# A change to a kernel

A Trainium2 kernel in Tile. Each change is traced through the code before it is run; then its result is given, and at the end why.

## The inputs

From the reference program:

~~~python
D_MODEL = 1024
BATCH = 1
SEQ = 512
DEPTH = 1
N_MEM = 256
EPS = 1e-6
GLA_HEADS = 4
GLA_DK = D_MODEL // (2 * GLA_HEADS)
GLA_DV = D_MODEL // GLA_HEADS
GLA_RANK = 16
GLA_GATE_NORM = 16.0
GLA_CHUNK = 64
DSA_HEADS = 8
DSA_KV_HEADS = 2
DSA_HD = D_MODEL // DSA_HEADS
IDX_HEADS = 8
IDX_DIM = 64
TOPK_MAX = 256
Q_BLOCK = 128
REL_BUCKETS = 32
REL_MAX_DIST = 128
X_HEADS = 4
X_HD = D_MODEL // X_HEADS
N_BRANCH = 3
SPLIT_SIZES = (
    GLA_HEADS * GLA_DK,
    GLA_HEADS * GLA_DK,
    GLA_HEADS * GLA_DV,
    GLA_RANK,
    GLA_HEADS * GLA_DV,
    DSA_HEADS * DSA_HD,
    DSA_KV_HEADS * DSA_HD,
    DSA_KV_HEADS * DSA_HD,
    IDX_HEADS * IDX_DIM,
    IDX_DIM,
    IDX_HEADS,
    DSA_HEADS * DSA_HD,
    X_HEADS * X_HD,
    X_HEADS * X_HD,
    N_BRANCH * D_MODEL,
)
W_IN_COLS = 11352
kernel_name = "hybrid_gla_dsa_memxattn_gated_merge"
_drawn_inputs = setup_inputs
def setup_inputs(seed: int = 0) -> dict:
    key = jax.random.key(seed)
    ks = jax.random.split(key, 16)
    D = D_MODEL
    def w(k, shape, fan_in):
        return jax.random.normal(k, shape, jnp.float32) * (fan_in ** -0.5)
    def gain(k, shape):
        return 1.0 + 0.05 * jax.random.normal(k, shape, jnp.float32)
    return {
        "x": jax.random.normal(ks[0], (BATCH, SEQ, D), jnp.float32),
        "mem": jax.random.normal(ks[1], (BATCH, N_MEM, D), jnp.float32),
        "g_pre": gain(ks[2], (DEPTH, D)),
        "g_post": gain(ks[3], (DEPTH, D)),
        "g_mem": gain(ks[4], (DEPTH, D)),
        "w_in": w(ks[5], (DEPTH, D, W_IN_COLS), D),
        "w_gla_a_up": w(ks[6], (DEPTH, GLA_RANK, GLA_HEADS * GLA_DK), GLA_RANK),
        "b_gla_a": 0.1 * jax.random.normal(ks[7], (DEPTH, GLA_HEADS * GLA_DK), jnp.float32),
        "g_gla": gain(ks[8], (DEPTH, GLA_DV)),
        "rel_bias": 0.5 * jax.random.normal(ks[9], (REL_BUCKETS, DSA_HEADS), jnp.float32),
        "w_mem_kv": w(ks[10], (DEPTH, D, 2 * X_HEADS * X_HD), D),
        "w_gla_out": w(ks[11], (DEPTH, GLA_HEADS * GLA_DV, D), GLA_HEADS * GLA_DV),
        "w_dsa_out": w(ks[12], (DEPTH, DSA_HEADS * DSA_HD, D), DSA_HEADS * DSA_HD),
        "w_x_out": w(ks[13], (DEPTH, X_HEADS * X_HD, D), X_HEADS * X_HD),
        "w_o": w(ks[14], (DEPTH, D, D), D),
    }
def setup_inputs(seed=0):
    import zlib
    import numpy as np
    out = dict(_drawn_inputs(seed))
    spreads = {}
    factors = {'g_mem': 8.0, 'w_gla_a_up': 5.002, 'b_gla_a': 8.0, 'g_gla': 8.0, 'rel_bias': 6.899}
    for name, (base, spread) in spreads.items():
        noise = np.random.default_rng([zlib.crc32(name.encode()), seed]).standard_normal(out[name].shape)
        drawn = base * np.exp(spread * noise) if base else spread * noise
        out[name] = __import__('jax').numpy.asarray(drawn.astype(out[name].dtype))
    for name, factor in factors.items():
        out[name] = (out[name] * factor).astype(out[name].dtype)
    return out
~~~

## The kernel

This version passes the check below. Parts that the changes do not touch are left out, as marked.

~~~python
import math
from contextlib import ExitStack
import numpy as np
import concourse.bass as bass
import concourse.tile as tile
from concourse import mybir
from concourse._compat import with_exitstack
F32 = mybir.dt.float32
F32R = mybir.dt.float32r
U8 = mybir.dt.uint8
AF = mybir.ActivationFunctionType
OP = mybir.AluOpType
AX = mybir.AxisListType
D = 1024
T = 512
M = 256
KT = 8
EPS = 1e-6
FMAX = 3.4028234663852886e38
FILL = -3.0e38
OFF = {}
_o = 0
# ... lines 23 to 27 left out
PAIRS = []
def _pair(name, a, b):
    PAIRS.append((name, a, b))
# ... lines 31 to 42 left out
NORMAL = ("gv", "dv")
PIDX = {n: i for i, (n, _, _) in enumerate(PAIRS)}
@with_exitstack
def trunk(ctx, tc, x, x_t, mem, w_in, w_c, w_kv, w_out, w_o, cols, g_mem, g_post, w_up, rel, onehot, out):
    nc = tc.nc
    pe, act, dve, pool, sp = nc.tensor, nc.scalar, nc.vector, nc.gpsimd, nc.sync
    const = ctx.enter_context(tc.tile_pool(name="const", bufs=1))
    keep = ctx.enter_context(tc.tile_pool(name="keep", bufs=1))
    wp = ctx.enter_context(tc.tile_pool(name="wp", bufs=1))
    wk = ctx.enter_context(tc.tile_pool(name="wk", bufs=1))
    sm = ctx.enter_context(tc.tile_pool(name="sm", bufs=24))
    ps = ctx.enter_context(tc.tile_pool(name="ps", bufs=1, space=bass.MemoryType.PSUM))
    dr = ctx.enter_context(tc.tile_pool(name="dr", bufs=1, space=bass.MemoryType.DRAM))
    NW2 = 19
    PSB = {"mm": 2, "at": 3, "tp": 2, "ac": 1}
    def psum(tag, name):
        return ps.tile([128, 512], F32, name=name, tag=tag, bufs=PSB[tag])
    def s8(name, n):
        return sm.tile([128, n], F32, name=name, tag="sm", padded_shape=[128, 8])
    def w2(name, dt=F32, n=512):
        return wk.tile([128, n], dt, name=name, tag="w2", bufs=NW2)
    def w4(name, dt=F32, n=1024):
        return wk.tile([128, n], dt, name=name, tag="w4", bufs=4)
    def k2(tag, name, dt=F32, n=512):
        return keep.tile([128, n], dt, name=name, tag=tag, bufs=8)
    def kv4(name, shape, dt):
        return keep.tile([128] + shape, dt, name=name, tag="kva", bufs=4)
    def f(ap):
        return ap.bitcast(F32)
    def high(hi, src, scale=1.0):
        act.activation(hi, src, AF.Copy, scale=scale)
    def low(lo, src, hi, scale=1.0):
        if isinstance(scale, float) and scale == 1.0:
            dve.tensor_tensor(lo, src, f(hi), op=OP.subtract)
        else:
            dve.scalar_tensor_tensor(lo, src, scale, f(hi), op0=OP.mult, op1=OP.subtract)
    def split(hi, lo, src, scale=1.0):
        high(hi, src, scale)
        low(lo, src, hi, scale)
    def mm3(o, lh, ll, rh, rl, first=True, last=True):
        pe.matmul(o, lh, rh, start=first, stop=False)
        pe.matmul(o, lh, rl, start=False, stop=False)
        pe.matmul(o, ll, rh, start=False, stop=last)
    chunks, loads = [], []
    def add_chunks(src, normal, n=2):
        loads.append([src, n, None])
        for i in range(n):
            chunks.append([len(loads) - 1, i, normal, None])
    state = {"load": 0, "split": 0}
    def load_next(parts=1):
        if state["load"] == len(loads):
            return
        e = loads[state["load"]]
        state["load"] += 1
        src, n, _ = e
        e[2] = wp.tile([128, n, 1024], F32, name="wraw", tag="wraw", bufs=2)
        for i in range(parts):
            c = slice(i * n // parts, (i + 1) * n // parts)
            sp.dma_start(e[2][:, c], src[:, c])
    def chunk_shape(normal):
        if normal is None:
            return [128, 2, 512], "p (k m) -> p k m", dict(m=512)
        if normal:
            return [128, 2, 4, 128], "p (c k m) -> p c k m", dict(c=2, m=128)
        return [128, KT, 128], "p (k m) -> p k m", dict(m=128)
    def split_next(dst=None):
        c = state["split"]
        state["split"] += 1
        li, i, normal, _ = chunks[c]
        shape, pat, kw = chunk_shape(normal)
        if dst is None:
            dst = [wp.tile(shape, F32R, name=n, tag=n, bufs=4) for n in ("whi", "wlo")]
        src = loads[li][2][:, i].rearrange(pat, **kw)
        high(dst[0], src)
        late.append((low, (dst[1], src, dst[0])))
        chunks[c][3] = dst
        if i == loads[li][1] - 1:
            load_next()
    late = []
    def flush():
        while late:
            fn, a = late.pop(0)
            fn(*a)
    def need(c, now=False):
        while state["split"] <= min(c, len(chunks) - 1):
            split_next()
        if now:
            flush()
    units, slots = [], {}
    where = {}
    def unit(name, quarter, done):
        where[name] = len(units)
        units.append((quarter, done))
    def at(name, s, fn, *a):
        slots.setdefault(4 * where[name] + s, []).append((fn, a))
    def unit_t(name, rhs, done, n=T):
        c = len(units)
        o = []
        def quarter(q):
            if q == 0:
                o.append(psum("mm", name))
            wh, wl = chunks[c][3]
            for k in (2 * q, 2 * q + 1):
                rh, rl = rhs(k)
                mm3(o[0][:, :n], wh[:, k], wl[:, k], rh, rl, k == 0, k == KT - 1)
        unit(name, quarter, lambda: done(o[0]))
    def unit_n(name, first, lhs, tiles, done):
        o = []
        def quarter(q):
            if q == 0:
                o.append(psum("mm", name))
            n = len(tiles)
            for i in range(2 * n * q, 2 * n * q + 2 * n):
                j, k = divmod(i, KT)
                wh, wl = chunks[first + k // 4][3]
                ah, al = lhs(k, tiles[j])
                mm3(o[0][:, 256 * j:256 * j + 256], ah, al, wh[:, :, k % 4], wl[:, :, k % 4],
                    k == 0, k == KT - 1)
        unit(name, quarter, lambda: done(o[0]))
    hh = keep.tile([128, KT, T], F32R, name="hh", tag="hh")
    hl = keep.tile([128, KT, T], F32R, name="hl", tag="hl")
    def h_rhs(k):
        return hh[:, k], hl[:, k]
    def h_lhs(k, tt):
        t = slice(128 * tt, 128 * tt + 128)
        return hh[:, k, t], hl[:, k, t]
    gh, gl = [], []
    def g_rhs(k):
        return gh[k], gl[k]
    def g_lhs(k, tt):
        t = slice(128 * tt, 128 * tt + 128)
        return gh[k][:, t], gl[k][:, t]
    def win_t(name, done, **kw):
        add_chunks(w_in[PIDX[name]], False)
        for i in range(2):
            unit_t(f"{name}.{i}", kw.get("rhs", h_rhs), lambda p, i=i: done(i, p), kw.get("n", T))
    def win_n(name, done, lhs=h_lhs):
        add_chunks(w_in[PIDX[name]], True)
        first = len(units)
        for i in range(2):
            unit_n(f"{name}.{i}", first, lhs, (2 * i, 2 * i + 1), lambda p, i=i: done(i, p))
    ident = const.tile([128, 128], F32)
    pool.memset(ident, 1.0)
    pool.affine_select(ident, ident, pattern=[[1, 128]], compare_op=OP.is_equal, fill=0.0,
                       base=0, channel_multiplier=-1)
    mhalf = const.tile([128, 8], F32)
    pool.memset(mhalf, -0.5)
    zeros = w2("zeros", F32R)
    dve.memset(f(zeros), 0.0)
    rmask = k2("yl", "rmask")
    pool.memset(rmask, 1.0)
    pool.memset(rmask.rearrange("p (c s) -> p c s", s=64)[:, :, 0:1], 0.0)
    uph = k2("yl", "uph", F32R)
    pool.memset(f(uph), 0.0)
    ar = k2("yl", "ar", F32R)
    pool.memset(f(ar), 0.0)
    cmask_f = w2("cmask_f", n=128)
    pool.memset(cmask_f, 1.0)
    pool.affine_select(cmask_f, cmask_f, pattern=[[1, 128]], compare_op=OP.is_ge, fill=0.0,
                       base=0, channel_multiplier=-1)
    cmask = const.tile([128, 128], U8)
    attz = const.tile([128, 4, 128], F32)
    pool.memset(attz, 0.0)
    maskadd = [const.tile([128, 128 * (b + 1)], F32, name=f"madd{b}") for b in range(4)]
    pool.memset(maskadd[0], 0.0)
    pool.affine_select(maskadd[0], maskadd[0], pattern=[[-1, 128]], compare_op=OP.is_ge,
                       fill=-1e30, base=0, channel_multiplier=1)
    col = const.tile([128, 14], F32)
    ba, ggla, gpre = col[:, 0:4], col[:, 4:6], col[:, 6:14]
    def rstd_of(v, n):
        r = s8("rstd", n)
        pool.tensor_tensor(r, v, mhalf[:, :n], op=OP.pow)
        return r
    def norm_sq(xt, xn):
        ss = s8("ss", 2)
        for i in range(2):
            act.activation(xn[i], xt[i], AF.Square, scale=1.0 / 32, accum_out=ss[:, i:i + 1])
        return ss
    def norm_scale(xt, xn, ss, g):
        v = s8("var", 1)
        dve.scalar_tensor_tensor(v, ss[:, 0:1], EPS, ss[:, 1:2], op0=OP.add, op1=OP.add)
        r = rstd_of(v, 1)
        for i in range(2):
            dve.scalar_tensor_tensor(xn[i], xt[i], r[:, 0:1], g[i], op0=OP.mult, op1=OP.mult)
    def norm_turn(xn, dst, tags=("tp", "tp")):
        pts = []
        for i in range(2):
            p = psum(tags[i], "xps")
            for j in range(4):
                pe.transpose(p[:, 128 * j:128 * j + 128], xn[i][:, 128 * j:128 * j + 128], ident)
            pts.append(p.rearrange("p (k t) -> p k t", k=4))
            high(dst(i)[0], pts[i])
        return lambda: [low(dst(i)[1], pts[i], dst(i)[0]) for i in range(2)]
    R = {}
    def dv_done(tt, p):
        split(R["dvh"][:, tt], R["dvl"][:, tt], p[:, :256], R["rstd"][:, tt:tt + 1])
    win_n("dv", None)
    def dv_half(half, po):
        wh, wl = chunks[half][3]
        for p, ks in ((0, (0, 1)), (0, (2, 3)), (1, (0, 1, 2, 3)), (2, (0, 1, 2, 3))):
            for k in ks:
                for tt in range(4):
                    ah, al = g_lhs(4 * half + k, tt)
                    pe.matmul(po[tt][:, :256], al if p == 1 else ah, (wl if p == 2 else wh)[:, :, k],
                              start=half + p + k == 0, stop=(half, p, k) == (1, 2, 3))
    def rstd_row():
        p = psum("tp", "rps")
        for tt in range(4):
            pe.matmul(p[:, 128 * tt:128 * tt + 128], R["rstd"][:, tt:tt + 1].to_broadcast([128, 128]),
                      ident, start=True, stop=True)
        R["row"] = w2("row")
        act.activation(R["row"], p, AF.Copy)
    def h_norm(k):
        xt = R["xt"][k // 2][:, k % 2]
        dve.scalar_tensor_tensor(xt, xt, gpre[:, k:k + 1], R["row"], op0=OP.mult, op1=OP.mult)
        split(hh[:, k], hl[:, k], xt)
    def pc_done(o):
        p = w2("pc")
        dve.tensor_tensor(p, o, R["row"], op=OP.mult)
        ikh, ikl = k2("yl", "ikh", F32R), k2("yl", "ikl", F32R)
        alow = k2("yl", "alow")
        high(ar[64:80], p[64:80])
        act.activation(alow[64:128], p[64:128], AF.Copy)
        high(ikh[0:64], p[0:64])
        low(ikl[0:64], p[0:64], ikh[0:64])
        sp.dma_start(f(ar[32:48]), f(ar[64:80]))
        sp.dma_start(f(ikh[64:128]), f(ikh[0:64]))
        sp.dma_start(f(ikl[64:128]), f(ikl[0:64]))
        R.update(ikh=ikh, ikl=ikl, alow=alow)
    def gate_operands():
        alow, up = R["alow"], R["upraw"]
        t = w2("at_", F32R)
        high(t[96:112], alow[96:112])
        low(ar[96:112], alow[96:112], t[96:112])
        high(uph[64:80], up[64:80])
        high(uph[96:112], up[96:112])
        high(t[32:48], up[32:48])
        low(uph[32:48], up[32:48], t[32:48])
    iw = const.tile([128, 4, 8], F32)
    def turn_iw():
        p = psum("tp", "iwps")
        for tt in range(4):
            pe.transpose(p[:, 64 * tt:64 * tt + 64],
                         R["alow"][64:128, 128 * tt:128 * tt + 128], ident[64:128, 64:128])
        act.activation(iw, p[:, 0:256].rearrange("p (t c) -> p t c", t=4)[:, :, 16:24], AF.Copy,
                       scale=(8.0 ** -0.5) * (64.0 ** -0.5))
    add_chunks(w_c, False, 1)
    unit_t("pc", g_rhs, pc_done)
    GV = {}
    def gv_done(h, i, p):
        if i == 0:
            GV[h] = [w4(n, F32R).rearrange("p (t d) -> p t d", t=4) for n in ("vh", "vl")]
        vh, vl = GV[h]
        if h == 0:
            for j in range(2):
                tt = 2 * i + j
                split(vh[:, tt], vl[:, tt], p[:, 256 * j:256 * j + 256], R["rstd"][:, tt:tt + 1])
            return
        split(vh[:, 2 * i:2 * i + 2], vl[:, 2 * i:2 * i + 2], p.rearrange("p (t d) -> p t d", t=2))
    win_n("gv0", lambda i, p: gv_done(0, i, p), g_lhs)
    def gate_log(h):
        if h == 0:
            R["e"] = [kv4("ebig", [2, 512], F32) for _ in range(2)]
            R["m"] = []
        p = psum("at", "pla")
        pe.matmul(p, uph[:, 128 * h:128 * h + 128], ar, start=True, stop=True)
        e = R["e"][h // 2][:, h % 2]
        act.activation(e, p, AF.Abs, bias=ba[:, h:h + 1])
        m = w2("la_m")
        dve.tensor_scalar(m, p, ba[:, h:h + 1], 0.0, op0=OP.add, op1=OP.min)
        act.activation(e, e, AF.Exp, scale=-1.0)
        R["m"].append(m)
    cum = []
    def gate_ln(i):
        act.activation(R["e"][i], R["e"][i], AF.Ln, bias=1.0)
    def gate_sum(h):
        m = R["m"][h]
        dve.tensor_tensor(m, m, R["e"][h // 2][:, h % 2], op=OP.subtract)
        c = k2("yh", f"cum{h}")
        dve.tensor_tensor_scan(c, rmask, m, 0.0, op0=OP.mult, op1=OP.add)
        cum.append(c)
    for k in range(8):
        at(("pc", "gv0.0")[k // 4], k % 4, h_norm, k)
    at("gv0.0", 0, gate_operands)
    at("gv0.0", 2, turn_iw)
    for h in range(4):
        at("gv0.1", h, gate_log, h)
    iqs = []
    def iq_done(i, p):
        ev, od = k2("acc", "iqe", F32R, 384), k2("acc", "iqo", F32R, 384)
        high(ev[0:64], p[0:64, :384])
        high(od[64:128], p[64:128, :384])
        l = w2("iql", F32R, 384)
        low(l[0:64], p[0:64, :384], ev[0:64])
        low(l[64:128], p[64:128, :384], od[64:128])
        sp.dma_start(f(ev[64:128]), f(l[0:64]))
        sp.dma_start(f(od[0:64]), f(l[64:128]))
        iqs.extend([ev, od])
    for i in range(2):
        win_t(f"iq{i}", iq_done, n=384, rhs=lambda k: (hh[:, k, 128:512], hl[:, k, 128:512]))
    at("iq0.0", 2, gate_ln, 0)
    at("iq0.0", 3, gate_ln, 1)
    def score(b, h):
        n = 128 * (b + 1)
        sc = maskadd[b]
        qsl = slice(128 * (b - 1), 128 * b)
        p = psum("at", "pis")
        pe.matmul(p[:, :n], iqs[h][:, qsl], R["ikh"][:, :n], start=True, stop=False)
        pe.matmul(p[:, :n], iqs[h][:, qsl], R["ikl"][:, :n], start=False, stop=True)
        r = w2("relu")
        act.activation(r[:, :n], p[:, :n], AF.Relu)
        if h == 0:
            dve.tensor_scalar(sc, r[:, :n], iw[:, b, 0:1], None, op0=OP.mult)
        else:
            dve.scalar_tensor_tensor(sc, r[:, :n], iw[:, b, h:h + 1], sc, op0=OP.mult, op1=OP.add)
        if h == 7:
            pool.affine_select(sc[:, 128 * b:n], sc[:, 128 * b:n], pattern=[[-1, 128]],
                               compare_op=OP.is_ge, fill=FILL, base=0, channel_multiplier=1)
    M8 = {}
    def topk_max():
        for b in range(1, 4):
            M8[b] = s8("m8", 8)
            dve.max(out=M8[b], in_=maskadd[b])
    def topk_drop():
        for b in range(1, 4):
            dve.match_replace(out=maskadd[b], in_to_replace=M8[b], in_values=maskadd[b],
                              imm_value=-FMAX)
    def topk_mask():
        for sc in maskadd[1:]:
            dve.tensor_scalar(sc, sc, -FMAX, -1e30, op0=OP.not_equal, op1=OP.mult)
    SKEW = 128 * 641
    bs = dr.tile([8, 640], F32, name="bs")
    bd = dr.tile([8, SKEW], F32, name="bd")
    def bias_load():
        R["oh"] = w4("oh", n=640)
        sp.dma_start(R["oh"][0:32], onehot)
    def bias_rows():
        brow = w4("brow", n=640)
        for c0, c1 in ((0, 512), (512, 640)):
            p = psum("at", "prel")
            pe.matmul(p[0:8, :c1 - c0], R["relt"], R["oh"][0:32, c0:c1], start=True, stop=True)
            act.activation(brow[0:8, c0:c1], p[0:8, :c1 - c0], AF.Copy)
        sp.dma_start(bs, brow[0:8, 0:640])
    def bias_spread():
        sp.dma_start(bd.rearrange("h (p m) -> h p m", m=641)[:, :, 0:640],
                     bs[:, None, :].to_broadcast([8, 128, 640]))
    acc = [None] * 8
    yh = [None] * 8
    yl = [None] * 8
    zs = {}
    def y_split(i, y):
        yh[i], yl[i] = k2("yh", f"yh{i}", F32R), k2("yl", f"yl{i}", F32R)
        split(yh[i], yl[i], y)
    def z_done(name, i, p):
        th = w2("th")
        act.activation(th, p, AF.Tanh, scale=0.5)
        dve.scalar_tensor_tensor(th, th, 1.0, p, op0=OP.add, op1=OP.mult)
        zs[name, i] = th
    def z_units(name):
        win_t(name, lambda i, p: z_done(name, i, p))
    gth = {}
    def gate_done(b, j, p):
        th = w2("gth")
        act.activation(th, p, AF.Tanh, scale=0.5)
        gth[b, j] = th
    def gate_units(b, jp):
        win_t(f"gate{b}{jp}", lambda i, p: gate_done(b, 2 * jp + i, p))
    def out_done(b, j, p):
        th = gth[b, j]
        if b == 0:
            acc[j] = k2("acc", f"acc{j}")
            dve.scalar_tensor_tensor(acc[j], th, 1.0, p, op0=OP.add, op1=OP.mult)
        else:
            dve.scalar_tensor_tensor(th, th, 1.0, p, op0=OP.add, op1=OP.mult)
            dve.tensor_tensor(acc[j], acc[j], th, op=OP.add)
    def out_units(b, jp):
        add_chunks(w_out[4 * b + jp], False)
        for i in range(2):
            j = 2 * jp + i
            unit_t(f"out{b}{j}", lambda k: (yh[k], yl[k]), lambda p, j=j: out_done(b, j, p))
    def c8(ap):
        return ap.rearrange("p (c s) -> p c s", s=64)
    G = [dict() for _ in range(4)]
    def gla_pair(h, name, n):
        if h:
            return [k2("acc", name + e, F32R, n) for e in "hl"]
        if name == "q2":
            return [w2(name + e, F32R, n) for e in "hl"]
        t = kv4(name, [2, 512], F32R)
        return t[:, 0, :n], t[:, 1, :n]
    def gla_exps(h):
        g, c = G[h], cum[h]
        eb, enb, et = w2("eb"), w2("enb"), w2("et")
        dve.tensor_tensor(c8(et), c8(c)[:, :, 63:64].to_broadcast([128, 8, 64]), c8(c),
                          op=OP.subtract)
        act.activation(eb, c, AF.Exp, scale=1.0 / 16)
        act.activation(enb, c, AF.Exp, scale=-1.0 / 16)
        act.activation(et, et, AF.Exp, scale=1.0 / 16)
        dec = c8(eb)[:, :, 63]
        pd = s8("pd", 4)
        dve.tensor_tensor(pd, dec[:, 0:8:2], dec[:, 1:8:2], op=OP.mult)
        g.update(eb=eb, enb=enb, et=et, pd=pd)
    def gla_q(h, p):
        g = G[h]
        eb = g["eb"]
        qd = w2("qd")
        dve.scalar_tensor_tensor(qd, p, 128.0 ** -0.5, eb, op0=OP.mult, op1=OP.mult)
        q2 = w2("q2", n=384)
        act.activation(c8(q2)[:, 0:6:2], c8(qd)[:, 2:8:2], AF.Copy)
        dve.tensor_tensor(c8(q2)[:, 1:6:2], c8(qd)[:, 3:8:2],
                          c8(eb)[:, 2:8:2, 63:64].to_broadcast([128, 3, 64]), op=OP.mult)
        q2h, q2l = gla_pair(h, "q2", 384)
        split(q2h, q2l, q2)
        g.update(qd=qd, q2h=q2h, q2l=q2l)
    def gla_k(h, p):
        g = G[h]
        kd, kte, kk = w2("kd"), w2("kte", n=256), w2("kk", n=384)
        et, eb = g["et"], g["eb"]
        dve.tensor_tensor(kd, p, g["enb"], op=OP.mult)
        dve.tensor_tensor(c8(kte), c8(p)[:, 0:8:2], c8(et)[:, 0:8:2], op=OP.mult)
        kk3 = kk.rearrange("p (c s) -> p c s", s=128)
        dve.tensor_tensor(kk3[:, :, 64:128], c8(p)[:, 1:6:2], c8(et)[:, 1:6:2], op=OP.mult)
        dve.tensor_tensor(kk3[:, :, 0:64], c8(kte)[:, 0:3],
                          c8(eb)[:, 1:6:2, 63:64].to_broadcast([128, 3, 64]), op=OP.mult)
        g.update(kd=kd, kte=kte, kk=kk)
    def gla_att(h, half):
        g = G[h]
        if half == 0:
            g["pa"] = psum("at", "pa")
        pa, qd = g["pa"], g["qd"]
        for p in (2 * half, 2 * half + 1):
            s = slice(128 * p, 128 * p + 128)
            pe.matmul(pa[:, s], g["kd"][:, s], qd[:, s], start=True, stop=True,
                      skip_group_check=True)
            pe.matmul(pa[0:64, 128 * p + 64:128 * p + 128], g["kte"][:, 64 * p:64 * p + 64],
                      qd[:, 128 * p + 64:128 * p + 128], start=True, stop=True,
                      skip_group_check=True)
        if half:
            dve.copy_predicated(attz, cmask[:, None, :].to_broadcast([128, 4, 128]),
                                pa.rearrange("p (a b) -> p a b", b=128))
            ah, al = [t.rearrange("p (a b) -> p a b", b=128) for t in gla_pair(h, "a", 512)]
            split(ah, al, attz)
            g.update(ah=ah, al=al)
    def gla_turn_k(h):
        g = G[h]
        tk = psum("tp", "tk")
        for p in range(3):
            pe.transpose(tk[:, 128 * p:128 * p + 128], g["kk"][:, 128 * p:128 * p + 128], ident)
        kkh, kkl = gla_pair(h, "kk", 384)
        split(kkh, kkl, tk[:, :384])
        g.update(kkh=kkh, kkl=kkl, S=[None])
    def gla_state(h, p):
# ... lines 495 to 499 left out
        S = w2("S", n=256)
# ... lines 501 to 514 left out
        on = g["on"]
        po = psum("at", "po")
# ... lines 517 to 535 left out
    def gla_y(h, i):
        to = psum("tp", "to")
        on = G[h]["on"]
        for p in range(4):
            pe.transpose(to[:, 128 * p:128 * p + 128],
                         on[:, 256 * p + 128 * i:256 * p + 128 * i + 128], ident)
        y = zs[f"gz{h}", i]
        dve.scalar_tensor_tensor(y, to, ggla[:, i:i + 1], y, op0=OP.mult, op1=OP.mult)
        y_split(2 * h + i, y)
# ... lines 545 to 550 left out
    Q = [dict() for _ in range(4)]
    def dk_done(i, p):
        if i == 0:
            R["kh"], R["kl"] = kv4("kh", [2, 512], F32R), kv4("kl", [2, 512], F32R)
        split(R["kh"][:, i], R["kl"][:, i], p)
    def dq_done(hp, i, p):
        qh, ql = w2("dqh", F32R), w2("dql", F32R)
        split(qh, ql, p, 128.0 ** -0.5)
        Q[hp][i] = qh, ql
    def dsa_start(hp):
        q = Q[hp]
        q["toe"] = [w2("toe") for _ in range(2)]
        for i in range(2):
            sp.dma_start(q["toe"][i], bass.AP(tensor=bd.tensor,
                                              offset=bd.offset + (2 * hp + i) * SKEW + 127,
                                              ap=[[640, 128], [1, 512]]))
        q["y"] = [w2("ydsa") for _ in range(2)]
    def dsa_bias(hp, c):
        qb, i = divmod(c, 2)
        n = 128 * (qb + 1)
        bm = w2("bm")
        pool.tensor_tensor(bm[:, :n], Q[hp]["toe"][i][:, 384 - 128 * qb:512], maskadd[qb], op=OP.add)
        Q[hp]["bm", c] = bm
# ... lines 574 to 603 left out
    def dsa_low(hp, c):
        qb, i = divmod(c, 2)
        q = Q[hp]
        pth, ptl = q["pt", qb]
        low(ptl[:, :qb + 1, i], q["tp", c], pth[:, :qb + 1, i])
    def dsa_norm(hp, c):
        n = 128 * (c // 2 + 1)
        bm = Q[hp]["bm", c]
        rc = s8("rc", 1)
        dve.reciprocal(rc, Q[hp]["su", c])
        dve.tensor_scalar(bm[:, :n], bm[:, :n], rc[:, 0:1], None, op0=OP.mult)
# ... lines 615 to 620 left out
        po = psum("ac", "pov")
# ... lines 622 to 628 left out
    def dsa_end(hp, i):
        y_split(2 * hp + i, Q[hp]["y"][i])
    def dsa_schedule(hp, name, step):
        def put(s, fn, *a):
            at(name, s, fn, hp, *a)
        put(-3, dsa_start)
        for c in range(8):
            put(4 + step * c, dsa_norm, c)
        for c in range(8):
            s = 2 + step * c
            put(max(s - 2, 1), dsa_bias, c)
            put(s, dsa_probs, c)
            put(s + 5, dsa_turn, c)
            put(s + 7, dsa_low, c)
            if c % 2:
                put(s + 9, dsa_out, c // 2)
# ... lines 645 to 654 left out
    def mem_load():
        gm = w4("gm")
        sp.dma_start(gm, bass.AP(tensor=g_mem.tensor, offset=g_mem.offset, ap=[[0, 128], [1, D]]))
        R["gm"] = gm
        R["mt"] = []
        for tt in range(2):
            mt = w4("mt")
            sp.dma_start(mt, mem[128 * tt:128 * tt + 128])
            R["mt"].append(mt)
        for i in range(2):
            mh.append(kv4(f"mh{i}", [4, 256], F32R))
            ml.append(kv4(f"ml{i}", [4, 256], F32R))
    def mem_sq(tt):
        xt = [R["mt"][tt][:, 512 * i:512 * i + 512] for i in range(2)]
        xn = [w2("xn") for _ in range(2)]
        R["mx", tt] = xt, xn, norm_sq(xt, xn)
    def mem_scale(tt):
        xt, xn, ss = R["mx", tt]
        norm_scale(xt, xn, ss, [R["gm"][:, 512 * i:512 * i + 512] for i in range(2)])
    def mem_turn(tt):
        t = slice(128 * tt, 128 * tt + 128)
        norm_turn(R["mx", tt][1], lambda i: (mh[i][:, :, t], ml[i][:, :, t]))()
    X = [dict() for _ in range(4)]
    def xq_done(h, i, p):
        qh, ql = w2("xqh", F32R), w2("xql", F32R)
        split(qh, ql, p, 1.0 / 16)
        X[h][i] = qh, ql
    def mk_done(h, i, p):
        if i == 0:
            X[h]["mk"] = w2("mkh", F32R), w2("mkl", F32R)
        a, b = X[h]["mk"]
        split(a[:, 256 * i:256 * i + 256], b[:, 256 * i:256 * i + 256], p[:, :256])
    def mv_done(h, i, p):
        if i == 0:
            X[h]["mv"] = w2("mvh", F32R), w2("mvl", F32R)
        a, b = X[h]["mv"]
        split(a[:, 256 * i:256 * i + 256], b[:, 256 * i:256 * i + 256], p[:, :256])
    def m_rhs(k):
        return mh[k // 4][:, k % 4], ml[k // 4][:, k % 4]
    def m_lhs(k, i):
        s = slice(128 * i, 128 * i + 128)
        return mh[k // 4][:, k % 4, s], ml[k // 4][:, k % 4, s]
    def xq_units(h):
        win_t(f"xq{h}", lambda i, p: xq_done(h, i, p))
    def mkv_units(h):
        add_chunks(w_kv[h], False)
        for i in range(2):
            unit_t(f"mk{h}.{i}", m_rhs, lambda p, i=i: mk_done(h, i, p), M)
        add_chunks(w_kv[4 + h], True)
        first = len(units)
        for i in range(2):
            unit_n(f"mv{h}.{i}", first, m_lhs, (i,), lambda p, i=i: mv_done(h, i, p))
    def x_logits(h, i, j):
        c = X[h]
        if j == 0:
            c["lg", i] = psum("at", "xlg")
        lg = c["lg", i]
        mkh, mkl = c["mk"]
# ... lines 713 to 716 left out
        if j:
            nm = s8("xnm", 2)
            dve.tensor_reduce(nm, lg.rearrange("p (t m) -> p t m", t=2), axis=AX.X, op=OP.max,
                              negate=True)
            e, su = w2("xe"), s8("xsu", 2)
            for j in range(2):
# ... lines 723 to 725 left out
    def x_norm(h, i):
        e, su = X[h]["e", i]
        rc = s8("xrc", 2)
        dve.reciprocal(rc, su)
        for j in range(2):
            dve.tensor_scalar(e[:, 256 * j:256 * j + 256], e[:, 256 * j:256 * j + 256],
                              rc[:, j:j + 1], None, op0=OP.mult)
    def x_turn(h, i):
        c = X[h]
        e = c["e", i][0]
        if i == 0:
            c["pt"] = [w4(n, F32R).rearrange("p (m t) -> p m t", m=2) for n in ("xpth", "xptl")]
        pth, ptl = c["pt"]
        tp = psum("tp", "xtp")
        for m in range(2):
            for j in range(2):
                pe.transpose(tp[:, 256 * m + 128 * j:256 * m + 128 * j + 128],
                             e[:, 256 * j + 128 * m:256 * j + 128 * m + 128], ident)
        t = slice(256 * i, 256 * i + 256)
        split(pth[:, :, t], ptl[:, :, t], tp.rearrange("p (m t) -> p m t", m=2))
    def x_out(h, i):
        c = X[h]
        pth, ptl = c["pt"]
        mvh, mvl = c["mv"]
        po = psum("ac", "xpo")
        for m in range(2):
            vsl = slice(256 * m + 128 * i, 256 * m + 128 * i + 128)
            mm3(po, mvh[:, vsl], mvl[:, vsl], pth[:, m], ptl[:, m], m == 0, m == 1)
        y = zs[f"xz{h}", i]
        dve.tensor_tensor(y, po, y, op=OP.mult)
        y_split(2 * h + i, y)
    xq_units(0)
# ... lines 758 to 773 left out
    out_units(2, 3)
    mg = [None] * 8
    def merged(j):
        mg[j] = w2(f"mgh{j}", F32R), w2(f"mgl{j}", F32R)
        split(mg[j][0], mg[j][1], acc[j], 0.25)
    F = {}
    def fin_load():
        F["g"] = [w2("gp") for _ in range(2)]
        for i in range(2):
            sp.dma_start(F["g"][i], bass.AP(tensor=g_post.tensor, offset=g_post.offset + 512 * i,
                                            ap=[[0, 128], [1, 512]]))
        F["x"] = []
        for tt in range(4):
            xt = w4("xres")
            sp.dma_start(xt, x[128 * tt:128 * tt + 128])
            F["x"].append(xt)
        F["o"] = [kv4(f"osb{t}", [1024], F32) for t in range(4)]
        F["ss"] = [s8(f"ssq{t}", 2) for t in range(4)]
        F["w"] = [keep.tile([128, 4, 1024], F32R, name=f"wB{n}", tag=n) for n in ("hh", "hl")]
    def fin_done(half, tt, p):
        hsl = slice(512 * half, 512 * half + 512)
        o, ss = F["o"][tt], F["ss"][tt]
        sq = w2("sq")
        act.activation(sq, p, AF.Square, scale=1.0 / 32, accum_out=ss[:, half:half + 1])
        if half:
            v = s8("var", 1)
            dve.scalar_tensor_tensor(v, ss[:, 0:1], EPS, ss[:, 1:2], op0=OP.add, op1=OP.add)
            r = rstd_of(v, 1)
        dve.tensor_tensor(o[:, hsl], p, F["g"][half], op=OP.mult)
        if half:
            for i in range(2):
                isl = slice(512 * i, 512 * i + 512)
                dve.scalar_tensor_tensor(o[:, isl], o[:, isl], r[:, 0:1], F["x"][tt][:, isl],
                                         op0=OP.mult, op1=OP.add)
                (sp, act)[i].dma_start(out[128 * tt:128 * tt + 128, isl], o[:, isl])
    def fin_unit(half, tt):
        first = wo_first + 4 * half
        o = []
        def quarter(q):
            if q == 0:
                o.append(psum("mm", "pfin"))
            t = slice(128 * tt, 128 * tt + 128)
            wh, wl = chunks[first + q][3]
            for k in (2 * q, 2 * q + 1):
                mm3(o[0], mg[k][0][:, t], mg[k][1][:, t], wh[:, k % 2], wl[:, k % 2],
                    k == 0, k == KT - 1)
        unit(f"fin{half}{tt}", quarter, lambda: fin_done(half, tt, o[0]))
    wo_first = len(chunks)
    for i in range(4):
        add_chunks(w_o[i], None)
    for half in range(2):
        for tt in range(4):
            fin_unit(half, tt)
    def split_b(i):
        split_next([w[:, i].rearrange("p (k m) -> p k m", m=512) for w in F["w"]])
    for i in range(24):
        at("gqk0.0", 2+i, score, 1 + i // 8, i % 8)
    for h in range(4):
        at("iq0.1", 1 + 4 * h, gate_sum, h)
    at("gqk0.0", 0, gla_exps, 0)
    for h in range(1, 4):
        at(f"gz{h - 1}.1", 0, gla_exps, h)
    for h in range(4):
        z = f"gz{h}"
        if h == 0:
            at(z + ".0", 0, gla_att, h, 0)
            at(z + ".0", 1, gla_att, h, 1)
            at(z + ".0", 2, gla_turn_k, h)
            for p in range(3):
                at(z + ".1", 2*p, gla_state, h, p)
            after = 6
        else:
            v = f"gv{h}"
            at(v + ".1", 0, gla_att, h, 0)
            at(v + ".1", 1, gla_att, h, 1)
            at(v + ".1", 2, gla_turn_k, h)
            for p in range(3):
                at(z + ".0", 2+p, gla_state, h, p)
            after = 2
        at(z + ".1", after, gla_out, h, 0)
        at(z + ".1", after + 2, gla_out, h, 1)
        at(z + ".1", after + 10, gla_y, h, 0)
        at(z + ".1", after + 12, gla_y, h, 1)
    for i in range(16):
        at("gv1.0", 2 + 7 * i, topk_max)
        at("gv1.0", 5 + 7 * i, topk_drop)
    at("gv1.0", 2 + 7 * 16, topk_mask)
    at("iq0.0", 0, bias_load)
    at("iq1.0", 1, bias_rows)
    at("gz1.0", 0, bias_spread)
    dsa_schedule(0, "gate02.0", 3)
    for i in range(2):
        at("dq1.0", i, dsa_end, 0, i)
    for hp in range(1, 4):
        dsa_schedule(hp, f"dz{hp}.1", 2)
        for i in range(2):
            at(f"dz{hp}.1", 26 + i, dsa_end, hp, i)
    at("gate12.0", 0, mem_load)
    for tt in range(2):
        at("out14", 4 * tt, mem_sq, tt)
        at("out14", 4 * tt + 2, mem_scale, tt)
        at("out14", 4 * tt + 5, mem_turn, tt)
    for h in range(4):
        n = f"mv{h}.0"
        for i in range(2):
            for j in range(2):
                at(n, 1 + 4 * i + 2 * j, x_logits, h, i, j)
        at(n, 5, x_norm, h, 0)
        at(n, 9, x_norm, h, 1)
        at(n, 9, x_turn, h, 0)
        at(n, 11, x_turn, h, 1)
        at(n, 13 if h == 0 else 17, x_out, h, 0)
        at(n, 15 if h == 0 else 19, x_out, h, 1)
    at("out24", 1, fin_load)
    for j in range(7):
        at(f"out2{j + 1}", 1, merged, j)
    at("fin00", 0, merged, 7)
    for i in range(4):
        at(f"fin0{i}", 1, split_b, i)
    with tc.manual_schedule():
        R["xt"] = [w4(f"xt{k}").rearrange("p (k t) -> p k t", k=2) for k in range(4)]
        xs = [kv4(f"x{tt}", [1024], F32) for tt in range(4)]
        act.dma_start(col, cols)
        wdv = wp.tile([128, 2, 1024], F32, name="wraw", tag="wraw", bufs=2)
        loads[0][2] = wdv
        state["load"] = 1
        for half in range(2):
            sp.dma_start(wdv[:, half], loads[0][0][:, half])
            for k in (2 * half, 2 * half + 1):
                sp.dma_start(R["xt"][k], x_t[:, 2 * k:2 * k + 2])
        sp.dma_start(xs[0], x[0:128])
        sp.dma_start(xs[1], x[128:256])
        load_next()
        sp.dma_start(xs[2], x[256:384])
        sp.dma_start(xs[3], x[384:512])
        R["upraw"] = w2("upraw")
        for r0 in (32, 64, 96):
            sp.dma_start(R["upraw"][r0:r0 + 16], w_up)
        R["relt"] = const.tile([32, 8], F32, name="relt")
        sp.dma_start(R["relt"], rel)
        warm = s8("warm", 1)
        act.activation(warm[0:1], f(zeros)[0:1, 0:1], AF.Square)
        idle = psum("ac", "idle")
        for i in range(12):
            pe.matmul(idle, zeros[:, 0:128], zeros, start=True, stop=True)
        po = [psum(t, "dvps") for t in ("mm", "mm", "at", "at")]
        for half in range(2):
            need(half, True)
            for k in range(4 * half, 4 * half + 4):
                gh.append(k2("yh", f"gh{k}", F32R))
                gl.append(k2("acc", f"gl{k}", F32R))
                split(gh[k], gl[k], R["xt"][k // 2][:, k % 2], gpre[:, k:k + 1])
            dv_half(half, po)
        ss, v = s8("ss", 4), s8("var", 4)
        for tt in range(4):
            act.activation(xs[tt], xs[tt], AF.Square, scale=1.0 / 32, accum_out=ss[:, tt:tt + 1])
        dve.tensor_scalar(v, ss, EPS, None, op0=OP.add)
        R["rstd"] = const.tile([128, 4], F32, name="rstd")
        pool.tensor_tensor(R["rstd"], v, mhalf[:, :4], op=OP.pow)
        rstd_row()
        need(2, True)
        R["dvh"], R["dvl"] = kv4("dvh", [4, 256], F32R), kv4("dvl", [4, 256], F32R)
        for tt in range(4):
            dv_done(tt, po[tt])
        dve.tensor_copy(cmask, cmask_f)
        need(3, True)
        for u in range(2, len(units)):
            quarter, done = units[u]
            for s in range(4):
                quarter(s)
                flush()
                if s == 1 and u < wo_first:
                    need(u + 2)
                if s == 3 and u + 2 < wo_first and chunks[u + 2][2]:
                    need(u + 3)
                if s == 2 and u == wo_first - 1 or s == 0 and u == wo_first:
                    need(u + 3, True)
                if s == 3:
                    done()
                for fn, a in slots.pop(4 * u + s, []):
                    fn(*a)
        for k in sorted(slots):
            for fn, a in slots[k]:
                fn(*a)
def _bucket(d):
    d = max(d, 0)
    if d < 16:
        return d
    return min(31, 16 + int(math.log(d / 16.0) / math.log(8.0) * 16))
def _layout(inputs):
    def pairs(w, starts, normal=False):
        w4 = w.reshape(KT, 128, w.shape[1])
        r = []
        for s in starts:
            a = np.stack([w4[:, :, c:c + 128] for c in s], 0)
            if normal:
                a = a.reshape(2, 2, 4, 128, 128).transpose(3, 1, 0, 2, 4)
            else:
                a = a.transpose(2, 0, 1, 3)
            r.append(a.reshape(128, len(s), 1024))
        return np.ascontiguousarray(np.stack(r))
    w = np.asarray(inputs["w_in"])[0]
    a = {}
    a["x"] = np.ascontiguousarray(np.asarray(inputs["x"])[0])
    a["x_t"] = np.ascontiguousarray(a["x"].T.reshape(KT, 128, T).transpose(1, 0, 2))
    a["mem"] = np.ascontiguousarray(np.asarray(inputs["mem"])[0])
    a["w_in"] = np.concatenate([pairs(w, [p[1:]], p[0][:2] in NORMAL) for p in PAIRS])
# ... lines 981 to 984 left out
    wc[:, 96:112] = wc[:, 64:80]
    a["w_c"] = pairs(wc, [(0,)])[0]
    four = [(256 * j, 256 * j + 128) for j in range(4)]
    wkv = np.asarray(inputs["w_mem_kv"])[0]
    a["w_kv"] = np.concatenate([pairs(wkv, four), pairs(wkv[:, D:], four, True)])
    a["w_out"] = np.concatenate([pairs(np.asarray(inputs[n])[0], four)
                                 for n in ("w_gla_out", "w_dsa_out", "w_x_out")])
    wo = np.asarray(inputs["w_o"])[0].reshape(2, 2, 2, 128, 2, 512)
    a["w_o"] = np.ascontiguousarray(wo.transpose(4, 0, 3, 1, 2, 5).reshape(4, 128, 2, 1024))
    a["cols"] = np.ascontiguousarray(np.concatenate([
        np.asarray(inputs["b_gla_a"])[0].reshape(4, 128).T,
        np.asarray(inputs["g_gla"])[0].reshape(2, 128).T,
        np.asarray(inputs["g_pre"])[0].reshape(KT, 128).T], axis=1))
    a["g_mem"] = np.ascontiguousarray(np.asarray(inputs["g_mem"])[0:1])
    a["g_post"] = np.ascontiguousarray(np.asarray(inputs["g_post"])[0:1])
# ... lines 1000 to 1006 left out
def build(arrays):
    import concourse.bacc as bacc
    nc = bacc.Bacc("TRN2", target_bir_lowering=False, num_devices=1)
    aps = [nc.dram_tensor(n, v.shape, mybir.dt.from_np(v.dtype), kind="ExternalInput").ap()
           for n, v in arrays.items()]
    out = nc.dram_tensor("out", (T, D), F32, kind="ExternalOutput").ap()
    with tile.TileContext(nc) as tc:
        trunk(tc, *aps, out)
    return nc
def kernel(**inputs):
    from concourse.bass_utils import run_bass_kernel_spmd
    arrays = _layout(inputs)
    nc = build(arrays)
    r = run_bass_kernel_spmd(nc, [arrays], core_ids=[0])
    return r.results[0]["out"].reshape(1, T, D)
~~~

## The check

Each version is built for the chip and then run in the instruction-level simulator with its race detector on. The run must end, and the outputs must be finite and agree with the reference within bounds. A version can fail by a data race, a semaphore race, a deadlock, NaN or inf, wrong values, a read of memory that it has not written, or a refusal by the build. The simulator fills memory that was never written with NaN and refuses most reads of bytes that still belong to an earlier tile. Tile gives a tile its slot at its first write; tiles of one tag take their slots in the order in which the code first writes them, while other ready work may be reordered; a deadlock over slots is found when the kernel is built. The race detector takes semaphore waits and drains, with what follows from them, as order. Queue order serves between TensorE's matmuls and transposes, except in the row-tile case below; on another engine it does not order a compute instruction's write after an earlier compute instruction's read, whatever the distance. It also counts as data races, when nothing orders them, two engines on one PSUM bank and 32-partition quadrant, reads included; two matmuls from different row tiles of one tiling mode into one bank and quadrant; and two Pool instructions in which different Q7 cores both read or both write the same 16 partitions, the cores being counted from each operand's start partition. A wait on an engine's compute instruction covers its earlier compute instructions. Most reads of SBUF or PSUM bytes last written under another tensor's name are refused, padding included.

## Change 1, to the kernel above

~~~diff
--- before.py
+++ after.py
@@ -253,9 +253,11 @@
         R["row"] = w2("row")
         act.activation(R["row"], p, AF.Copy)
     def h_norm(k):
-        xt = R["xt"][k // 2][:, k % 2]
-        dve.scalar_tensor_tensor(xt, xt, gpre[:, k:k + 1], R["row"], op0=OP.mult, op1=OP.mult)
-        split(hh[:, k], hl[:, k], xt)
+        if k < KT:
+            xt = R["xt"][k // 2][:, k % 2]
+            dve.scalar_tensor_tensor(xt, xt, gpre[:, k:k + 1], R["row"], op0=OP.mult, op1=OP.mult)
+        if k:
+            split(hh[:, k - 1], hl[:, k - 1], R["xt"][(k - 1) // 2][:, (k - 1) % 2])
     def pc_done(o):
         p = w2("pc")
         dve.tensor_tensor(p, o, R["row"], op=OP.mult)
@@ -286,8 +288,6 @@
                          R["alow"][64:128, 128 * tt:128 * tt + 128], ident[64:128, 64:128])
         act.activation(iw, p[:, 0:256].rearrange("p (t c) -> p t c", t=4)[:, :, 16:24], AF.Copy,
                        scale=(8.0 ** -0.5) * (64.0 ** -0.5))
-    add_chunks(w_c, False, 1)
-    unit_t("pc", g_rhs, pc_done)
     GV = {}
     def gv_done(h, i, p):
         if i == 0:
@@ -300,6 +300,8 @@
             return
         split(vh[:, 2 * i:2 * i + 2], vl[:, 2 * i:2 * i + 2], p.rearrange("p (t d) -> p t d", t=2))
     win_n("gv0", lambda i, p: gv_done(0, i, p), g_lhs)
+    add_chunks(w_c, False, 1)
+    unit_t("pc", g_rhs, pc_done)
     def gate_log(h):
         if h == 0:
             R["e"] = [kv4("ebig", [2, 512], F32) for _ in range(2)]
@@ -321,27 +323,40 @@
         c = k2("yh", f"cum{h}")
         dve.tensor_tensor_scan(c, rmask, m, 0.0, op0=OP.mult, op1=OP.add)
         cum.append(c)
-    for k in range(8):
-        at(("pc", "gv0.0")[k // 4], k % 4, h_norm, k)
-    at("gv0.0", 0, gate_operands)
-    at("gv0.0", 2, turn_iw)
-    for h in range(4):
-        at("gv0.1", h, gate_log, h)
+    at("gv0.0", 0, rstd_row)
+    for tt in range(4):
+        at("gv0.0", 1 + tt // 2, lambda tt=tt: dv_done(tt, R["dvps"][tt]))
+    for k in range(9):
+        at("gv0.0", 3 + k, h_norm, k)
     iqs = []
-    def iq_done(i, p):
-        ev, od = k2("acc", "iqe", F32R, 384), k2("acc", "iqo", F32R, 384)
-        high(ev[0:64], p[0:64, :384])
-        high(od[64:128], p[64:128, :384])
+    def iq_done(u, i, o):
+        if u == 0:
+            p = w2("iqf", n=384)
+            dve.tensor_tensor(p, o[:, :384], R["row"][:, 128:512], op=OP.mult)
+            tag = ("yl", None)[i]
+        else:
+            p, tag = o[:, :384], "acc"
+        ev, od = [k2(tag, n, F32R, 384) if tag else w2(n, F32R, 384) for n in ("iqe", "iqo")]
+        high(ev[0:64], p[0:64])
+        high(od[64:128], p[64:128])
         l = w2("iql", F32R, 384)
-        low(l[0:64], p[0:64, :384], ev[0:64])
-        low(l[64:128], p[64:128, :384], od[64:128])
+        low(l[0:64], p[0:64], ev[0:64])
+        low(l[64:128], p[64:128], od[64:128])
         sp.dma_start(f(ev[64:128]), f(l[0:64]))
         sp.dma_start(f(od[0:64]), f(l[64:128]))
         iqs.extend([ev, od])
-    for i in range(2):
-        win_t(f"iq{i}", iq_done, n=384, rhs=lambda k: (hh[:, k, 128:512], hl[:, k, 128:512]))
-    at("iq0.0", 2, gate_ln, 0)
-    at("iq0.0", 3, gate_ln, 1)
+    def iq_rhs(u):
+        if u:
+            return lambda k: (hh[:, k, 128:512], hl[:, k, 128:512])
+        return lambda k: (gh[k][:, 128:512], gl[k][:, 128:512])
+    for u in range(2):
+        win_t(f"iq{u}", lambda i, p, u=u: iq_done(u, i, p), n=384, rhs=iq_rhs(u))
+    at("iq0.0", 0, gate_operands)
+    at("iq0.0", 2, turn_iw)
+    for h in range(4):
+        at("iq0.1", h, gate_log, h)
+    at("iq1.0", 0, gate_ln, 0)
+    at("iq1.0", 1, gate_ln, 1)
     def score(b, h):
         n = 128 * (b + 1)
         sc = maskadd[b]
@@ -829,7 +844,7 @@
     for i in range(24):
         at("gqk0.0", 2+i, score, 1 + i // 8, i % 8)
     for h in range(4):
-        at("iq0.1", 1 + 4 * h, gate_sum, h)
+        at("iq1.0", 2 + 2 * h, gate_sum, h)
     at("gqk0.0", 0, gla_exps, 0)
     for h in range(1, 4):
         at(f"gz{h - 1}.1", 0, gla_exps, h)
@@ -858,8 +873,8 @@
         at("gv1.0", 2 + 7 * i, topk_max)
         at("gv1.0", 5 + 7 * i, topk_drop)
     at("gv1.0", 2 + 7 * 16, topk_mask)
-    at("iq0.0", 0, bias_load)
-    at("iq1.0", 1, bias_rows)
+    at("iq0.0", 3, bias_load)
+    at("iq1.1", 1, bias_rows)
     at("gz1.0", 0, bias_spread)
     dsa_schedule(0, "gate02.0", 3)
     for i in range(2):
@@ -901,11 +916,9 @@
             sp.dma_start(wdv[:, half], loads[0][0][:, half])
             for k in (2 * half, 2 * half + 1):
                 sp.dma_start(R["xt"][k], x_t[:, 2 * k:2 * k + 2])
-        sp.dma_start(xs[0], x[0:128])
-        sp.dma_start(xs[1], x[128:256])
         load_next()
-        sp.dma_start(xs[2], x[256:384])
-        sp.dma_start(xs[3], x[384:512])
+        for tt in range(4):
+            sp.dma_start(xs[tt], x[128 * tt:128 * tt + 128])
         R["upraw"] = w2("upraw")
         for r0 in (32, 64, 96):
             sp.dma_start(R["upraw"][r0:r0 + 16], w_up)
@@ -916,27 +929,24 @@
         idle = psum("ac", "idle")
         for i in range(12):
             pe.matmul(idle, zeros[:, 0:128], zeros, start=True, stop=True)
-        po = [psum(t, "dvps") for t in ("mm", "mm", "at", "at")]
+        R["dvps"] = [psum(t, "dvps") for t in ("at", "at", "at", "ac")]
         for half in range(2):
             need(half, True)
             for k in range(4 * half, 4 * half + 4):
                 gh.append(k2("yh", f"gh{k}", F32R))
                 gl.append(k2("acc", f"gl{k}", F32R))
                 split(gh[k], gl[k], R["xt"][k // 2][:, k % 2], gpre[:, k:k + 1])
-            dv_half(half, po)
+            dv_half(half, R["dvps"])
+        need(3, True)
         ss, v = s8("ss", 4), s8("var", 4)
         for tt in range(4):
             act.activation(xs[tt], xs[tt], AF.Square, scale=1.0 / 32, accum_out=ss[:, tt:tt + 1])
+        dve.tensor_copy(cmask, cmask_f)
         dve.tensor_scalar(v, ss, EPS, None, op0=OP.add)
         R["rstd"] = const.tile([128, 4], F32, name="rstd")
         pool.tensor_tensor(R["rstd"], v, mhalf[:, :4], op=OP.pow)
-        rstd_row()
-        need(2, True)
+        need(4, True)
         R["dvh"], R["dvl"] = kv4("dvh", [4, 256], F32R), kv4("dvl", [4, 256], F32R)
-        for tt in range(4):
-            dv_done(tt, po[tt])
-        dve.tensor_copy(cmask, cmask_f)
-        need(3, True)
         for u in range(2, len(units)):
             quarter, done = units[u]
             for s in range(4):
~~~

### Trace

1. The diff, in order.
 - `h_norm`: the scaling of slice k and the split of slice k-1 are staggered. It touches the four `R["xt"]` tiles (tag w4), `hh` and `hl`.
 - `pc` moves behind `gv0` in both chunks and units.
 - Slots: `rstd_row`, `dv_done` and nine `h_norm` calls now hang on `gv0.0`.
 - `iq_done`, `iq_rhs`: iq0 reads `gh`/`gl` and is scaled afterwards by `R["row"]`. Its outputs go to tag yl (i=0) and tag w2 (i=1); iq1 keeps acc.
 - The gate, `gate_sum` and bias slots move later.
 - x loads: `load_next()` comes before all four `xs` DMAs.
 - `dvps` banks become at, at, at, ac, and the splits of chunks 3 and 4 move ahead of the loop.

2. Unit and chunk numbers. Before: dv 0,1; pc 2; gv0 3,4; iq0 5,6; iq1 7,8. After: dv 0,1; gv0 2,3; pc 4; iq0 5,6; iq1 7,8. `win_n("gv0")` takes `first = len(units)` = 2, and its chunks are 2 and 3. `pc` is unit 4 with chunk 4. `need(3, True)` and `need(4, True)` make chunks 2, 3 and 4 before the loop. Chunk 4 takes the whi/wlo slot of chunk 0, whose last reader is `dv_half(0)`. At u=3, s=1, `need(5)` takes the slot of chunk 1; at u=4, `need(6)` takes that of chunk 2, after both gv0 units. The indices are consistent.

3. Raw weights. load 0 is dv, load 1 is gv0, load 2 is w_c with n=1. Chunk 1 triggers load 2, chunk 3 triggers load 3, chunk 4 triggers load 4. Two wraw slots serve them: each DMA waits on the SP queue for a `low` on VectorE that is emitted a little later. VectorE does not need that DMA to run the `low`, so no cycle arises.

4. PSUM. Three at banks and the ac bank hold dv sums. `idle` held ac and has no accesses after its twelve matmuls. gv0.0 and gv0.1 take the two mm banks, and `rstd_row` takes tp. `dv_done` reads the dv banks at unit 2, s=1 (tt 0,1) and s=2 (tt 2,3). The next at request is `gate_log` at iq0.1. Closed.

5. Values of iq0. `gh+gl` is x times g_pre. `p = o[:, :384] * R["row"][:, 128:512]` multiplies tokens 128 to 511 by their own rstd, which equals the old product up to rounding. `row` is written by `rstd_row` at unit 2, s=0, ahead of `pc_done` at unit 4 and `iq_done` at units 5 and 6. The new operation has one PSUM input and one SBUF input, which is legal on VectorE. The SBUF operands of each `low` start both at 0 or both at 64. Closed.

6. Does `h_norm` cover every slice? k=0 scales slice 0 only; k=4 scales slice 4 and splits slice 3; k=8 skips the scaling and splits slice 7. The calls sit at slots 8+3+k, that is 11 (unit 2, s=3) to 19 (unit 4, s=3). iq1.0, the first reader of `hh` in the printed order, is unit 7. Coverage is complete.

7. Tag yl, 8 slots: rmask, uph, ar, ikh, ikl, alow make 6, plus iqe and iqo of iq0.0 makes 8. It fits. Tag yh: `gh` now lives through iq0.1 (unit 6), and `cum0` is written at unit 7, s=2. Tag acc: `gl` likewise, and iq1.0 writes at unit 7, s=3. Closed. Tag w2 gains two tiles held until the b=3, h=3 score. The peak there depends on left-out lines of `gla_state` and is left undecided.

8. Tag w4, 4 slots. `R["xt"] = [w4(f"xt{k}")... for k in range(4)]` fills all four by DMA. Each is held until its two slices are scaled and split. `gv_done` asks for two more: `GV[h] = [w4(n, F32R)... for n in ("vh", "vl")]`. Question: is an `xt` free when `vh` is first written?

9. Before the change: h_norm 0 to 3 ran at unit 2, and 4, 5, 6 at unit 3, s=0,1,2. `done()` of gv0.0 at unit 3, s=3 thus found xt0, xt1 and xt2 finished, so three slots were available for `vh` and `vl`. After the change: gv0.0 is unit 2. At s=3 the loop runs `done()` first and the slot functions after it. The first h_norm call is slot 11, which is exactly that s=3. So no h_norm has been emitted when `gv_done(0, 0, p)` writes `vh`. Live w4 tiles: 4 of 4; requested: 2.

10. Could the wait resolve? `split(vh[:, tt], ...)` begins with `act.activation(hi, ...)` on ScalarE, which needs a w4 slot. xt0 is released after `split(hh[:, 0], ...)` and `split(hh[:, 1], ...)`, emitted by h_norm(1) and h_norm(2) at unit 3, s=0 and s=1. Their `high` parts are also ScalarE instructions, behind the `vh` one. The Trainium skill's PSUM page states that the ScalarE queue is strict FIFO. In emitted order, ScalarE waits at `vh` for a release that lies further down its own queue. The VectorE side repeats the pattern: `low(vl)` precedes the scaling of slice 0. Unlike step 3, waiter and releaser share an engine.

11. Could reordering rescue it? h_norm needs only `row`, `gpre`, `xt` and the resident `hh`/`hl`, so a scheduler free to move ready work could lift it above `gv_done`. But the body stands under `with tc.manual_schedule():`, and the slot table and the `late` list place instructions by hand, which points to each engine keeping the written order. On that reading the cycle is certain on every run and is found when slots are assigned.

12. Remaining places. `bias_load` and `bias_rows` ask for w4 at unit 5 and unit 8, when every xt would be done, so they add nothing. `cmask` is copied before its first use. `gate_operands` at unit 5 follows `pc_done`, which writes `alow`, and precedes `gate_log` at unit 6.

13. Weighing. Indices, banks, scaling and tags yl, yh and acc close. The fault is in tag w4: `vh` is written while xt0 to xt3 hold all four slots, and their releasing reads come later on the same in-order engines. It precedes any output, so a slot deadlock at build is expected. The remaining doubt is whether the manual schedule may lift `h_norm` past the blocked write.

Verdict before the run: it deadlocks (chance of passing: 13 in 100).

### Result

The version deadlocked.

~~~text
DeadlockException: Deadlock detected!
Tile vh_388 (needed by I-390, InstActivation from kernel.py::73) is waiting for a slot of tag 'w4' of pool 'wk' (bufs=4); all of that tag's slots are held by xt0_111, xt1_112, xt2_113, xt3_114.
Tile wraw_483 (needed by I-484, InstDMACopy from kernel.py::101) is waiting for a slot of tag 'wraw' (without tag= or offset=, a tile's tag is its name) of pool 'wp' (bufs=2); all of that tag's slots are held by wraw_302, wraw_319.
Tile pc_464 (needed by I-465, InstMatmult from kernel.py::83) is waiting for a slot of tag 'mm' of pool 'ps' (bufs=2); all of that tag's slots are held by gv0.0_324, gv0.1_395.
If the tiles on a line above must be live at the same time, raise bufs= for their tag or give some of them another tag.
  line 1029, in kernel: nc = build(arrays)
  line 1023, in build: with tile.TileContext(nc) as tc:
~~~

## Trying a fix

Steps 9 and 10 found it: `vh_388` is that `vh`, `xt0_111` to `xt3_114` hold w4's four slots, and `3 + k` set it off. `wraw_483` and `pc_464` wait behind it. Calls 0 to 4 of `h_norm` must precede `gv_done(0, 0, p)`, since no added buffer is needed then.

~~~diff
--- before.py
+++ after.py
@@ -328,5 +328,5 @@
         at("gv0.0", 1 + tt // 2, lambda tt=tt: dv_done(tt, R["dvps"][tt]))
     for k in range(9):
-        at("gv0.0", 3 + k, h_norm, k)
+        at("gv0.0", k // 2, h_norm, k)
     iqs = []
     def iq_done(u, i, o):
~~~

Calls 0 to 5 now run in slots 8 to 10, after `rstd_row`, so slices 0 to 4 are split and xt0 and xt1 are free when `vh` and `vl` are written in slot 11. Call 8 falls in slot 12, long before iq1.0. No buffer is added. The open risk is tag w2: `iqe` and `iqo` of iq0.1 stay live into the scores, and the peak of 19 rests on left-out lines. A pass is still the likelier result. Chance of passing: 77 in 100.

The patched version passed the check.

The run confirms that six `h_norm` calls ahead of `gv_done(0, 0, p)` free the slots, and that w2 holds; the patched version was not run on a chip. This cures the fault, adds no buffer and keeps the stagger and the new unit order, giving up the one-call-per-step spacing. "must precede" is too strong: giving the xt tiles or `vh` and `vl` another tag with free slots would serve too.

## Why change 1 failed

A tile needs a free slot at its first write, and a slot is freed by the last use of its holder. A wait whose release stands later on the same in-order engine cannot end. The rule comes from Tile's slot allocation, and here `tc.manual_schedule()` keeps ScalarE's instructions in the written order. Before the change `pc` was unit 2, so seven `h_norm` calls came ahead of the first `gv_done`.

On a chip. The build stops while the instructions are being ordered, so no program exists and nothing reaches a chip.

The trace in hindsight. The forecast was right and reached the real cause. Steps 8 to 10 decided it, with the count of slots and the order on ScalarE. Step 11 rested on a guess, that `manual_schedule()` keeps the written order; the message bears it out here, since nothing lifted `h_norm` over the blocked write. Step 1 has two slips that do not touch the cause: `need(3, True)` already stood ahead of the loop, so by number only chunk 4's split moves there, and the last `gate_sum` call moves from slot 37 to slot 36, which is earlier. Step 7 left the `w2` peak open because of left-out `gla_state` lines; the patched version keeps the two added `w2` tiles and passed, so they cause no build deadlock there.

To carry over. When a unit is moved earlier in a hand-ordered schedule, or the calls that release tiles later, list for each tag with few slots the live tiles at its `done()`. Where no slot is free for a new tile, check that the last use of a holder does not stand behind the new tile's first write, on the same in-order engine or through other waits. A last use emitted later on another engine that does not depend on that write is no fault, as in step 3. Count the `done()` call ahead of the slot functions of the same step.
